# Four recurrent and attention branches, gated merge, output projection, gated feed-forward block

A Trainium2 kernel in Tile, and a series of changes to it. Each change is traced through the code, then its result is given.

Input rows are transposed on `PE` into three chunks `xh` and `xl`, a rounded part and its remainder, and `dense` multiplies them by weights split the same way, with three matmuls per contraction step in a PSUM bank. `wissue` streams the weights in `plan` order through the rotating `wr` and, for most entries, `wh` and `wl` buffers, and `wget` by default runs it two entries ahead of use. Each branch is a pair of generators, a projection `P_*` and a mixer `M_*`, which `weave` interleaves; `merge` then gates the branch output and passes partial sums through the DRAM tiles `mx_d`. Most large tiles share tag `T` with 19 slots, and a slot is taken at a tile's first write. Semaphores are derived from the tile accesses, and `pinned` additionally keeps chosen instructions in program order.

## The inputs

The reference program's inputs, by name, type and shape:

~~~text
x_prompt: float32 [1, 1024, 1024]
x_sample: float32 [1, 64, 1024]
cache_fox_k: float32 [1, 1, 1024, 8, 64]
cache_fox_v: float32 [1, 1, 1024, 8, 64]
cache_fox_logf: float32 [1, 1, 1024, 8]
state_mlstm_c: float32 [1, 1, 4, 64, 128]
state_mlstm_n: float32 [1, 1, 4, 64]
state_mlstm_m: float32 [1, 1, 4]
state_hgrn_s: float32 [1, 1, 4, 128, 128]
state_rglru_h: float32 [1, 1, 512]
state_rglru_conv: float32 [1, 1, 3, 512]
state_ffn_conv: float32 [1, 1, 2, 2048]
w_in: float32 [1, 1024, 6160]
b_in: float32 [1, 6160]
ml_norm_g: float32 [1, 512]
hg_norm_g: float32 [1, 512]
hg_lb_logits: float32 [1, 512]
rg_conv_w: float32 [1, 4, 512]
rg_conv_b: float32 [1, 512]
rg_w_a: float32 [1, 8, 64, 64]
rg_b_a: float32 [1, 512]
rg_w_x: float32 [1, 8, 64, 64]
rg_b_x: float32 [1, 512]
rg_lambda: float32 [1, 512]
w_mg: float32 [1, 4, 1024, 1024]
b_mg: float32 [1, 4, 1024]
w_br: float32 [1, 4, 512, 1024]
w_out: float32 [1, 1024, 1024]
ln1_g: float32 [1, 1024]
ln1_b: float32 [1, 1024]
w_ff_gate: float32 [1, 1024, 2048]
w_ff_up: float32 [1, 1024, 2048]
ff_conv_w: float32 [1, 3, 2048]
ff_conv_b: float32 [1, 2048]
w_ff_down: float32 [1, 2048, 1024]
ln2_g: float32 [1, 1024]
ln2_b: float32 [1, 1024]
~~~

## The kernel

This version passes the check below. Parts that the changes do not touch are left out, as marked.

~~~python
import math
from contextlib import ExitStack
import concourse.bass as bass
import concourse.tile as tile
from concourse import mybir
from concourse.masks import make_identity
from concourse._compat import with_exitstack
F32 = mybir.dt.float32
F32R = mybir.dt.float32r
BF16 = mybir.dt.bfloat16
U32 = mybir.dt.uint32
AF = mybir.ActivationFunctionType
OP = mybir.AluOpType
AX = mybir.AxisListType
PSUM = bass.MemoryType.PSUM
DRAM = bass.MemoryType.DRAM
P = 128
D = 1024
TP = 1024
TS = 64
T = TP + TS
NT = 9
CH = ((0, 384), (384, 384), (768, 320))
BIG = 1e30
TINY = 1e-30
ALPHA = 2.0 ** 0.25
NSLOT = 19
FGRP = ((0, 1), (2, 3), (4, 5), (6, 7), (8, 9), (10, 11), (12, 13, 14, 15))
ML_Q, ML_K, ML_V, ML_O, ML_I, ML_F = 0, 256, 512, 1024, 1536, 1540
FX_Q, FX_K, FX_V, FX_F = 1544, 2056, 2568, 3080
HG_F, HG_I, HG_Q, HG_G = 3088, 3600, 4112, 4624
RG_X, RG_G = 5136, 5648
PK_NG = 48
PK_HG = 52
PK_LB = 56
PK_CW = 60
PK_CB = 76
PK_BA = 80
PK_BX = 84
PK_LAM = 88
PK_SC = 92
PK_H0 = 104
PK1 = 108
PK_MG = 0
PK_FW = 32
PK_FB = 80
PK1B = 96
PK2 = 128
def bcol(c):
    if c < 1536:
        return c // P
    if c < 3080:
        return 12 + (c - 1544) // P
    return 24 + (c - 3088) // P
def tw(tt):
    return P if tt < 8 else TS
@with_exitstack
def trunk_kernel(ctx: ExitStack, tc: tile.TileContext, I, O, dbg=None):
    nc = tc.nc
    PE, V, S, G, SP = nc.tensor, nc.vector, nc.scalar, nc.gpsimd, nc.sync
    cp = ctx.enter_context(tc.tile_pool(name="cp", bufs=1))
    xp_ = ctx.enter_context(tc.tile_pool(name="xp", bufs=1))
    wp = ctx.enter_context(tc.tile_pool(name="wp", bufs=2))
    tp = ctx.enter_context(tc.tile_pool(name="tp", bufs=NSLOT))
    ps1 = ctx.enter_context(tc.tile_pool(name="ps1", bufs=2, space=PSUM))
    dp = ctx.enter_context(tc.tile_pool(name="dp", bufs=1, space=DRAM))
    uid = [0]
    temps = [None, None]
    def pinned(ins, on=True):
        if on:
            tc.keep_in_program_order(ins)
    def phase(s):
        if temps[0] is not None:
            temps[0].close()
        temps[0] = ExitStack()
        temps[1] = temps[0].enter_context(tc.tile_pool(name="sp" + s, bufs=3))
    ctx.callback(lambda: temps[0].close())
    phase("0")
    def nm(s):
        uid[0] += 1
        return f"{s}_{uid[0]}"
    def slot(shape=(P, T), dt=F32, s="t"):
        return tp.tile(list(shape), dt, tag="T", name=nm(s))
    def small(shape, s, bufs=3, dt=F32):
        return temps[1].tile(list(shape), dt, tag=s, name=nm(s), bufs=bufs)
    def bank(tag, n=512):
        return ps1.tile([P, n], F32, tag=tag, name=nm("ps" + tag))
    def const(shape, s, dt=F32):
        return cp.tile(list(shape), dt, tag=s, name=s)
# ... lines 90 to 126 left out
    def xtiles(s):
        for c, (n0, n) in enumerate(CH):
            xh[c] = xp_.tile([P, 8, n], F32R, tag=f"xh{c}", name=nm(s + "h"))
            xl[c] = xp_.tile([P, 8, n], F32R, tag=f"xl{c}", name=nm(s + "l"))
    def xsplit(src, tt):
        w = tw(tt)
        c, o = divmod(tt * P, 384)
        for kq in range(2):
            pt = bank("d" if kq else "m")
            p3 = pt.rearrange("p (a b) -> p a b", a=4)
            for j in range(4):
                k = 4 * kq + j
                PE.transpose(p3[:, j, 0:w], src[0:w, k * P:(k + 1) * P], ident[0:w, 0:w])
            hv = xh[c][:, 4 * kq:4 * kq + 4, o:o + w]
            S.activation(hv, p3[:, :, 0:w], AF.Copy)
            V.tensor_sub(xl[c][:, 4 * kq:4 * kq + 4, o:o + w], p3[:, :, 0:w], hv.bitcast(F32))
    def xsrc(tt):
        return I["x_prompt"][0, tt * P:(tt + 1) * P, :] if tt < 8 else I["x_sample"][0]
    plan = []
    def win(c0):
        return I["w_in"][0, :, c0:c0 + P].rearrange("(k p) c -> p k c", p=P)
    def plan_cons(m):
        for kind, e in (("mg", 0), ("mg", 1), ("mg", 2), ("mg", 3), ("mg", 4), ("mg", 5), ("br", 0), ("br", 2),
                        ("mg", 6), ("mg", 7), ("br", 4), ("br", 6)):
            wide = P if kind == "mg" else 2 * P
            plan.append(((kind, m, e), I["w_" + kind][0, m, :, e * P:e * P + wide].rearrange(
                "(k p) c -> p k c", p=P), 1024 // wide))
# ... lines 154 to 186 left out
    def wissue(upto, pin=False):
        while wptr[0] <= min(upto, len(plan) - 1):
            key, ap, a = plan[wptr[0]]
            raw = wp.tile([P, a, 1024 // a], F32, tag="wr", name=nm("wr"), bufs=2)
            pinned(SP.dma_start(raw, ap), pin)
            if key[0] == "out" and (key[1] == 1 or key[2] == 3):
                h = slot([P, a, 1024 // a], F32R, "woh")
                l = slot([P, a, 1024 // a], F32R, "wol")
            elif key[0] == "fd" and key[1] in FGRP[-1][:3]:
                j = key[1] - FGRP[-1][0]
                if j == 0:
                    wlast.extend(xp_.tile([P, 3, 1024], F32R, tag=t, name=nm("wd")) for t in ("xh0", "xl0"))
                h, l = wlast[0][:, j:j + 1, :], wlast[1][:, j:j + 1, :]
            else:
                h = wp.tile([P, a, 1024 // a], F32R, tag="wh", name=nm("wh"), bufs=3)
                l = wp.tile([P, a, 1024 // a], F32R, tag="wl", name=nm("wl"), bufs=3)
            G.tensor_scalar(h, raw, 1.0, 1.0, OP.mult, OP.mult)
            V.tensor_sub(l, raw, h.bitcast(F32))
            wtiles[key] = (h, l)
            wptr[0] += 1
    def wget(key, ahead=2):
        wissue(wpos[key] + ahead)
        return wtiles.pop(key)
    def mm3(ps, pairs):
        n = len(pairs)
        for i, (wh, wl, mh, ml) in enumerate(pairs):
            PE.matmul(ps, wh, mh, start=i == 0, stop=False)
            PE.matmul(ps, wh, ml, start=False, stop=False)
            PE.matmul(ps, wl, mh, start=False, stop=i == n - 1)
    def mm2(ps, pairs):
        n = len(pairs)
        for i, (w, mh, ml) in enumerate(pairs):
            PE.matmul(ps, w, mh, start=i == 0, stop=False)
            PE.matmul(ps, w, ml, start=False, stop=i == n - 1)
    def addup(dst, al, ps):
        V.scalar_tensor_tensor(dst, dst, al, ps[0:64], OP.mult, OP.add)
        V.tensor_tensor(dst, dst, ps[64:128], OP.add)
    def dense(key, evict, tag="d"):
        wh, wl = wget(key)
        for c, (n0, n) in enumerate(CH):
            ps = bank(tag)
            mm3(ps[:, :n], [(wh[:, k, :], wl[:, k, :], xh[c][:, k, :], xl[c][:, k, :]) for k in range(8)])
            evict(c, n0, n, ps[:, :n])
            yield
    def run(*gens):
        for g in gens:
            for _ in g:
                pass
    def chain(*gens):
        for g in gens:
            yield from g
    def weave(a, na, b, nb):
        live = [True, True]
        done = [0, 0]
        while live[0] or live[1]:
            i = 0 if live[0] and (not live[1] or done[0] * nb <= done[1] * na) else 1
            try:
                next((a, b)[i])
                done[i] += 1
            except StopIteration:
                live[i] = False
# ... lines 248 to 251 left out
    pk2r = slot([P, P], F32, "pk2r")
    xt = {}
    def xload(*tts):
        for tt in tts:
            xt[tt] = slot([P, D], F32, "xt")
            pinned(SP.dma_start(xt[tt][0:tw(tt)], xsrc(tt)))
    xload(0)
    wissue(0, True)
    xload(1, 2)
    wissue(1, True)
    xload(3, 4, 5)
    for dst, src in (
            (0, I["b_in"][0, 0:1536]), (12, I["b_in"][0, 1544:3080]), (24, I["b_in"][0, 3088:6160]),
            (PK_NG, I["ml_norm_g"][0]), (PK_HG, I["hg_norm_g"][0]), (PK_LB, I["hg_lb_logits"][0]),
            (PK_CW, I["rg_conv_w"][0].rearrange("a b -> (a b)")), (PK_CB, I["rg_conv_b"][0]),
            (PK_BA, I["rg_b_a"][0]), (PK_BX, I["rg_b_x"][0]), (PK_LAM, I["rg_lambda"][0]),
            (PK_SC, I["state_rglru_conv"][0, 0].rearrange("a b -> (a b)")), (PK_H0, I["state_rglru_h"][0, 0])):
        n = src.shape[0] // P
        pinned(SP.dma_start(pkr[dst:dst + n, :], src.rearrange("(r p) -> r p", p=P)))
    xload(6, 7, 8)
    for tt in range(3):
        xsplit(xt[tt], tt)
    pt = bank("s", 1024)
    PE.transpose(pt[:, 0:PK1], pkr[0:PK1, :], ident[0:PK1, 0:PK1])
    V.tensor_copy(pk, pt[:, 0:PK1])
    for dst, src in ((PK_MG, I["b_mg"][0].rearrange("a b -> (a b)")),
                     (PK_FW, I["ff_conv_w"][0].rearrange("a b -> (a b)")), (PK_FB, I["ff_conv_b"][0]),
                     (PK1B, I["state_ffn_conv"][0, 0].rearrange("a b -> (a b)"))):
        n = src.shape[0] // P
        pinned(SP.dma_start(pk2r[dst:dst + n, :], src.rearrange("(r p) -> r p", p=P)))
    PE.transpose(pt[:, 512:512 + PK2], pk2r[0:PK2, :], ident)
    V.tensor_copy(pk2, pt[:, 512:512 + PK2])
    def bc(c0):
        return pk[:, bcol(c0):bcol(c0) + 1]
    def log1p(dst, u, shape, s):
        w = small(shape, s + "w", 1)
# ... lines 288 to 333 left out
    zr_d = dp.tile([16, T], F32, name="zr_d")
    ls_d = dp.tile([16, T], F32, name="ls_d")
    cr_d = dp.tile([8, T], F32, name="cr_d")
    cc_d = dp.tile([8, TP], F32, name="cc_d")
    mr_d = dp.tile([4, T], F32, name="mr_d")
    me_d = dp.tile([8, 9], F32, name="me_d")
    mx_d = [[dp.tile([P, T], F32, name=f"mx_d{i}_{e}") for e in range(8)] for i in range(3)]
    def gate_rows():
        w16r = small([P, 8, 16], "w16r", 1)
        pinned(SP.dma_start(w16r[:, :, 0:8], I["w_in"][0, :, ML_I:ML_I + 8].rearrange("(k p) c -> p k c", p=P)))
        pinned(SP.dma_start(w16r[:, :, 8:16], I["w_in"][0, :, FX_F:FX_F + 8].rearrange("(k p) c -> p k c", p=P)))
        b16 = small([16, 1], "b16", 1)
        pinned(SP.dma_start(b16[0:8, :], I["b_in"][0, ML_I:ML_I + 8].rearrange("(p o) -> p o", o=1)))
        pinned(SP.dma_start(b16[8:16, :], I["b_in"][0, FX_F:FX_F + 8].rearrange("(p o) -> p o", o=1)))
        w48 = small([P, 8, 48], "w48", 1, F32R)
        wz = small([P, 8, 16], "wz", 1)
        V.memset(wz, 0.0)
        V.tensor_copy(w48[:, :, 16:32], wz)
        V.tensor_copy(w48[:, :, 0:16], w16r)
        V.tensor_sub(w48[:, :, 32:48], w16r, w48[:, :, 0:16].bitcast(F32))
        z = slot([16, T], F32, "z16")
        for c, (n0, n) in enumerate(CH):
            ps = bank("m")
            for k in range(8):
                PE.matmul(ps[0:48, :n], w48[:, k, :], xh[c][:, k, :], start=k == 0, stop=False)
                PE.matmul(ps[0:48, :n], w48[:, k, :], xl[c][:, k, :], start=False, stop=k == 7)
            S.activation(z[:, n0:n0 + n], ps[32:48, :n], AF.Identity, bias=b16)
            V.tensor_tensor(z[:, n0:n0 + n], ps[0:16, :n], z[:, n0:n0 + n], OP.add)
        SP.dma_start(zr_d, z)
        W = T // 8
        zz = small([P, W], "zz", 1)
        SP.dma_start(zz, zr_d.rearrange("r (g c) -> (r g) c", g=8))
        u = small([P, W], "zu", 1)
        S.activation(u, zz, AF.Abs)
        S.activation(u, u, AF.Exp, scale=-1.0)
        ll = small([P, W], "zll", 1)
        log1p(ll, u, [P, W], "lpz")
        V.scalar_tensor_tensor(ll, zz, 0.0, ll, OP.min, OP.subtract)
        SP.dma_start(ls_d.rearrange("r (g c) -> (r g) c", g=8), ll)
# ... lines 373 to 406 left out
    def ml_rows():
# ... lines 408 to 417 left out
        F = slot([4, T], F32, "mlF")
# ... lines 419 to 446 left out
        yield
        V.memset(mcol, 0.0)
        for j, src in enumerate((ii, gr, m)):
            pt = bank("m")
            p3 = pt[:, 0:36].rearrange("p (t h) -> p t h", t=9)
            for tt in range(NT):
                PE.transpose(p3[0:tw(tt), tt, :], src[:, tt * P:tt * P + tw(tt)], ident[0:4, 0:4])
            V.tensor_copy(mcol[:, 0:8, 4 * j:4 * j + 4], p3[:, 0:8, :])
            V.tensor_copy(mcol[0:TS, 8, 4 * j:4 * j + 4], p3[0:TS, 8, :])
            yield
    y_d = [[dp.tile([P, T], F32, name=f"y_d{m}_{j}") for j in range(3)] for m in range(4)]
    ylast = {}
    tails = []
    def flush(n=1):
        for t in tails[:n]:
            t()
        del tails[:n]
    ths = {}
    def yput(m, j, y):
        if j < 3:
            SP.dma_start(y_d[m][j], y)
        else:
            ylast[m] = y
    def gates(m, es):
        for e in es:
            th = slot([P, T], F32, "th")
            b = bhalf[:, m * 8 + e:m * 8 + e + 1]
            def ev(c, n0, n, ps, th=th, b=b):
                S.activation(th[:, n0:n0 + n], ps, AF.Tanh, bias=b, scale=0.5)
            ths[m, e] = th
            yield from dense(("mg", m, e), ev)
    def merge(m, it):
        res = []
        yh, yl = [], []
        g4 = gates(m, (4, 5))
        while tails:
            next(g4)
            flush()
        for j in range(4):
            if j < 3:
                y = slot(s="yr")
                SP.dma_start(y, y_d[m][j])
            else:
                y = ylast[m]
            h = slot([P, T], F32R, "yh")
            l = slot([P, T], F32R, "yl")
            S.activation(h, y, AF.Copy)
            V.tensor_sub(l, y, h.bitcast(F32))
            yh.append(h)
            yl.append(l)
        def br(e):
            wh, wl = wget(("br", m, e))
            for g in range(2):
                th = ths.pop((m, e + g))
                if it > 0:
                    prev = slot([P, T], F32, "prev")
                    SP.dma_start(prev, mx_d[it - 1][e + g])
                for c, (n0, n) in enumerate(CH):
                    ps = bank("m")
                    mm3(ps[:, :n], [(wh[:, k, g * P:(g + 1) * P], wl[:, k, g * P:(g + 1) * P],
                                     yh[k][:, n0:n0 + n], yl[k][:, n0:n0 + n]) for k in range(4)])
                    V.scalar_tensor_tensor(th[:, n0:n0 + n], th[:, n0:n0 + n], 1.0, ps[:, :n], OP.add, OP.mult)
                if it > 0:
                    G.tensor_tensor(th, th, prev, OP.add)
                if it < 3:
                    SP.dma_start(mx_d[it][e + g], th)
                else:
                    res.append(th)
        run(g4)
        br(0)
        br(2)
        run(gates(m, (6, 7)))
        br(4)
        br(6)
        return res
    SEG = ((0, TP, 3, 0), (TP, TS, TP + 6, TP + 3))
    wab = {}
    stD = const([P, 8, 4], "stD")
    def prep_rg():
        raw = slot([P, 4, 2, P], F32, "wabr")
        G.memset(raw, 0.0)
        for gi, nme in enumerate(("rg_w_a", "rg_w_x")):
            for b in range(2):
                r = slice(64 * b, 64 * b + 64)
                SP.dma_start(raw[r, :, gi, r],
                             I[nme][0].rearrange("(u b) d e -> b d u e", b=2)[b])
        h = slot([P, 4, 2, P], F32R, "wabh")
        G.tensor_scalar(h, raw, 1.0, 1.0, OP.mult, OP.mult)
        l = slot([P, 4, 2, P], F32R, "wabl")
        V.tensor_sub(l, raw, h.bitcast(F32))
        wab["h"], wab["l"] = h, l
    st = {}
    def P_D(u):
        xp = slot([P, TP + TS + 6], F32, "xp")
        V.memset(xp[:, 0:3], 0.0)
        V.tensor_copy(xp[:, TP + 3:TP + 6], pk[:, PK_SC + u:PK_SC + 12:4])
        b = bc(RG_X + u * P)
        def ev(c, n0, n, ps):
            n1 = min(n, TP - n0)
            S.activation(xp[:, 3 + n0:3 + n0 + n1], ps[:, 0:n1], AF.Identity, bias=b)
            if n1 < n:
                S.activation(xp[:, TP + 6:TP + 6 + TS], ps[:, n1:n], AF.Identity, bias=b)
        dx = dense(("in", RG_X + u * P), ev)
        gg = slot(s="gg")
        bg = bc(RG_G + u * P)
        def ev2(c, n0, n, ps):
            S.activation(gg[:, n0:n0 + n], ps, AF.Identity, bias=bg)
        dg = dense(("in", RG_G + u * P), ev2)
        if u:
            yield from dx
        else:
            for _ in range(2):
                next(dx)
                yield
                next(dg)
                yield
            next(dx)
            yield
        if u == 0:
            prep_rg()
        uc = slot(s="uc")
        for o, n, _, a in SEG:
            V.tensor_scalar(uc[:, o:o + n], xp[:, a:a + n], pk[:, PK_CW + u:PK_CW + u + 1],
                            pk[:, PK_CB + u:PK_CB + u + 1], OP.mult, OP.add)
            for j in range(1, 4):
                V.scalar_tensor_tensor(uc[:, o:o + n], xp[:, a + j:a + j + n],
                                       pk[:, PK_CW + 4 * j + u:PK_CW + 4 * j + u + 1],
                                       uc[:, o:o + n], OP.mult, OP.add)
        V.tensor_copy(stD[:, 2:5, u], xp[:, TP:TP + 3])
        V.tensor_copy(stD[:, 5:8, u], xp[:, T + 3:T + 6])
        if u:
            next(dg)
            yield
        uh = slot(dt=F32R, s="uh")
        S.activation(uh, uc, AF.Copy)
        ul = slot(dt=F32R, s="ul")
        V.tensor_sub(ul, uc, uh.bitcast(F32))
        yield from dg
        st["D", u] = uc, uh, ul, gg
    def M_D(u):
        uc, uh, ul, gg = st.pop(("D", u))
        gates = []
        for gi, pb in ((0, PK_BA), (1, PK_BX)):
            gt = slot(s="gt")
            for c, (n0, n) in enumerate(CH):
                ps = bank("m")
                mm3(ps[:, :n], [(wab["h"][:, u, gi, :], wab["l"][:, u, gi, :], uh[:, n0:n0 + n], ul[:, n0:n0 + n])])
                S.activation(gt[:, n0:n0 + n], ps[:, :n], AF.Sigmoid, bias=pk[:, pb + u:pb + u + 1])
                yield
            gates.append(gt)
        r, ig = gates
        V.tensor_tensor(ig, ig, uc, OP.mult)
# ... lines 599 to 628 left out
    def blk(t, n=34):
        return t.rearrange("p (a b) -> p a b", b=32)[:, 0:n, :]
    def P_C(u):
        z = slot(s="z")
        bf = bc(HG_F + u * P)
        def ev(c, n0, n, ps):
            S.activation(z[:, n0:n0 + n], ps, AF.Identity, bias=bf)
        yield from dense(("in", HG_F + u * P), ev)
        def silu2(dst, j):
            b, bh = bc(j + u * P), bsil[j][:, u:u + 1]
            def evs(c, n0, n, ps):
                t = small([P, 384], "sil", 2)
                S.activation(t[:, :n], ps, AF.Tanh, bias=bh, scale=0.5)
                S.activation(dst[:, n0:n0 + n], ps, AF.Identity, bias=b)
                V.scalar_tensor_tensor(dst[:, n0:n0 + n], t[:, :n], 1.0, dst[:, n0:n0 + n], OP.add, OP.mult)
            return evs
# ... lines 645 to 648 left out
        def evv(c, n0, n, ps):
            S.activation(vT[:, n0:n0 + n], ps, AF.Identity, bias=bi)
# ... lines 651 to 654 left out
    def M_C(u):
# ... lines 656 to 662 left out
        L = slot(s="L")
# ... lines 664 to 701 left out
        EX = small([P, 9, 4, 4], "EX", 2)
# ... lines 703 to 722 left out
        for src, dst, eng in ((vT, vt, 0), (kU, kt, 1)):
            for g0, g1 in ((0, 4), (4, 8), (8, 9)):
# ... lines 725 to 729 left out
                if eng:
                    S.activation(dst[0:w, g0:g1, :], p3[0:w, 0:g1 - g0, :], AF.Copy)
                else:
                    V.tensor_copy(dst[0:w, g0:g1, :], p3[0:w, 0:g1 - g0, :])
                yield
        ot = slot([P, 9, P], s="ot")
        ss = small([P, 9], "ss", 2)
        St = None
        def tail(g0, g1):
            w = tw(g0)
            n = (g1 - g0) * P if w == P else w
            pt = bank("m")
            for c in range(g0, g1):
                pinned(PE.transpose(pt[:, (c - g0) * P:(c - g0) * P + w], ot[0:w, c, :], ident[0:w, 0:w]), c == g0)
            cs = slice(g0 * P, g0 * P + n)
            V.scalar_tensor_tensor(gs[:, cs], pt[:, 0:n], ngh[:, 4 + u:5 + u], gs[:, cs], OP.mult, OP.mult)
            if g1 == NT:
                yput(2, u, gs)
        def scores(tt):
            w = tw(tt)
            nb = w // 32
            t0 = tt * P
            KX = small([P, 4, 4, 32], "KX", 2)
            k4 = kc[:, t0:t0 + w].rearrange("p (j b) -> p j b", b=32)
            V.tensor_tensor(KX[:, 0:nb, 0:nb, :],
                            k4.unsqueeze(1).to_broadcast([P, nb, nb, 32]),
                            EX[:, tt, 0:nb, 0:nb].unsqueeze(3).to_broadcast([P, nb, nb, 32]), OP.mult)
            pA = bank("m")
            for i in range(nb):
                PE.matmul(pA[32 * i:32 * i + 32, 0:w], qc[:, t0 + 32 * i:t0 + 32 * i + 32],
                          KX[:, i, 0:nb, :], start=True, stop=True)
            am = ams[tt % 3]
            V.copy_predicated(am[0:w, 0:w], triL[0:w, 0:w], pA[0:w, 0:w])
            return pA, am
        def flip(tt, pA, am):
            w = tw(tt)
            PE.transpose(pA[0:w, 256:256 + w], am[0:w, 0:w], ident[0:w, 0:w])
            at = small([P, P], "at", 2)
            S.activation(at[0:w, 0:w], pA[0:w, 256:256 + w], AF.Copy)
            return at
        def outs(tt, at, St):
            w = tw(tt)
            t0 = tt * P
            if tt == 8:
                St = small([P, P], "St", 3)
                SP.dma_start(St, I["state_hgrn_s"][0, 0, u])
            po = bank("s", 1024)
            PE.matmul(po[0:w, 0:P], at[0:w, 0:w], vt[0:w, tt, :], start=True, stop=St is None)
            if St is not None:
                PE.matmul(po[0:w, 0:P], qR[:, t0:t0 + w], St, start=False, stop=True)
            PE.matmul(po[:, 512:640], kt[0:w, tt, :], vt[0:w, tt, :], start=True, stop=True)
            V.tensor_copy(ot[0:w, tt, :], po[0:w, 0:P])
            sq = small([P, P], "sq", 1)
            S.activation(sq[0:w], po[0:w, 0:P], AF.Square, accum_out=ss[0:w, tt:tt + 1])
            Sn = small([P, P], "St", 3)
            if St is None:
                V.tensor_copy(Sn, po[:, 512:640])
            else:
                V.scalar_tensor_tensor(Sn, St, eT[:, tt:tt + 1], po[:, 512:640], OP.mult, OP.add)
            if tt >= 7:
                SP.dma_start(O["p_hg_s" if tt == 7 else "s_hg_s"][0, 0, u], Sn)
            if tt in (3, 7, 8):
                g0 = tt // 4 * 4
                sg = ss[0:w, g0:tt + 1]
                V.tensor_scalar(sg, sg, 1.0 / P, 1e-6, OP.mult, OP.add)
                G.tensor_tensor(sg, sg, mhalf[0:w].to_broadcast([w, tt + 1 - g0]), OP.pow)
                V.tensor_tensor(ot[0:w, g0:tt + 1, :], ot[0:w, g0:tt + 1, :],
                                sg.unsqueeze(2).to_broadcast([w, tt + 1 - g0, P]), OP.mult)
            return Sn
        a1 = scores(0)
        for tt in range(NT):
            a0 = a1
            if tt < 8:
                a1 = scores(tt + 1)
            St = outs(tt, flip(tt, *a0), St)
            if tt == 5:
                tail(0, 4)
            yield
        tails.extend((lambda: tail(4, 8), lambda: tail(8, 9)))
    qbd = []
    def P_B(u):
        r0, r1 = slice(0, 64), slice(64, 128)
        k32 = slot(s="fk")
        bk = bc(FX_K + u * P)
        def evk(c, n0, n, ps):
            S.activation(k32[:, n0:n0 + n], ps, AF.Identity, bias=bk)
        yield from dense(("in", FX_K + u * P), evk)
        kks = [slot(dt=F32R, s="fkk") for _ in range(2)]
        for kk, r, q in zip(kks, (r0, r1), (r1, r0)):
            G.tensor_scalar(kk[r], k32[r], 1.0, 1.0, OP.mult, OP.mult)
            V.tensor_sub(kk[q], k32[r], kk[r].bitcast(F32))
        ks = small([P, TS], "fks", 2)
        G.tensor_copy(ks, k32[:, TP:T])
        q32 = slot(s="fq")
        def evq(c, n0, n, ps):
            S.activation(q32[:, n0:n0 + n], ps, AF.Identity, bias=bq8[:, u:u + 1], scale=0.125)
# ... lines 826 to 833 left out
        def evv(c, n0, n, ps):
            S.activation(vT[:, n0:n0 + n], ps, AF.Identity, bias=bv)
        yield from dense(("in", FX_V + u * P), evv)
        st["B", u] = kks, ks, q32, vT
    def flat(ap, u):
        return ap.rearrange("t h d -> t (h d)")[:, u * P:(u + 1) * P]
# ... lines 840 to 852 left out
    def M_B(u):
# ... lines 854 to 880 left out
        def second(i, hh, Pt):
            PT = slot([P, 8, P], s="PT")
            transp(Pt, P, [(j * P, P) for j in range(i + 1)], PT)
            PTs.append(PT)
            if hh:
                full.append((i, PTs[:]))
                PTs.clear()
        def third():
            i, pair = full.pop()
            po = bank("m")
            for j in range(i + 1):
                for h in range(2):
                    PE.matmul(po[64 * h:64 * h + 64, 0:P], vt[:, j, 64 * h:64 * h + 64], pair[h][:, j, :],
                              start=j == 0, stop=j == i)
            S.activation(y[:, i * P:(i + 1) * P], po[:, 0:P], AF.Copy)
        for i in range(8):
            L = (i + 1) * P
# ... lines 898 to 981 left out
        PT = slot([P, 9, P], s="PT")
# ... lines 983 to 992 left out
        yield
    def P_A(u):
        kt = slot(s="mkt")
        bk = bk8[:, u:u + 1]
        def evk(c, n0, n, ps):
            S.activation(kt[:, n0:n0 + n], ps, AF.Identity, bias=bk, scale=0.125)
        yield from dense(("in", ML_K + u * P), evk)
        qt = slot(s="mqt")
        bq = bc(ML_Q + u * P)
        def evq(c, n0, n, ps):
            S.activation(qt[:, n0:n0 + n], ps, AF.Identity, bias=bq)
        yield from dense(("in", ML_Q + u * P), evq)
        vts, sos = [], []
        for hh in range(2):
            c0 = ML_V + (2 * u + hh) * P
            vT = slot(s="mvT")
            b = bc(c0)
            def evv(c, n0, n, ps, vT=vT, b=b):
                S.activation(vT[:, n0:n0 + n], ps, AF.Identity, bias=b)
            yield from dense(("in", c0), evv)
            vt = slot([P, 9, 129], s="mvt")
            G.memset(vt[:, :, 128:129], 1.0)
            for g0, g1 in ((0, 4), (4, 8), (8, 9)):
                w = tw(g0)
                pt = bank("m")
                p3 = pt.rearrange("p (a b) -> p a b", b=P)
                for tt in range(g0, g1):
                    PE.transpose(p3[0:w, tt - g0, :], vT[:, tt * P:tt * P + w], ident)
                V.tensor_copy(vt[0:w, g0:g1, 0:P], p3[0:w, 0:g1 - g0, :])
            vts.append(vt)
        for hh in range(2):
            c0 = ML_O + (2 * u + hh) * P
            so = slot(s="mso")
            b = boh[:, 2 * u + hh:2 * u + hh + 1]
            def evo(c, n0, n, ps, so=so, b=b):
                S.activation(so[:, n0:n0 + n], ps, AF.Tanh, bias=b, scale=0.5)
            yield from dense(("in", c0), evo)
            sos.append(so)
        st["A", u] = kt, qt, vts, sos
    def M_A(u):
        kt, qt, vts, sos = st.pop(("A", u))
        if u == 0:
            S.activation(mcol[:, :, 4:12], mcol[:, :, 4:12], AF.Exp)
            S.activation(mbc[:, 36:72], mbc[:, 36:72], AF.Exp)
        Gbs, aws, nums, mvs, C0s, Cs = [], [], [], [], [], [None, None]
        for hh in range(2):
            h = 2 * u + hh
            Gb = slot(s="mGb")
            SP.dma_start(Gb, mr_d[h:h + 1, :].partition_broadcast(P))
            G.tensor_tensor(Gb[:, 0:TP].rearrange("p (a b) -> p a b", b=P),
                            Gb[:, 0:TP].rearrange("p (a b) -> p a b", b=P),
                            maskU.unsqueeze(1).to_broadcast([P, 8, P]), OP.add)
            G.tensor_tensor(Gb[0:TS, TP:T], Gb[0:TS, TP:T], maskU[0:TS, 0:TS], OP.add)
            aw = small([P, 9], "aw", 2)
            V.tensor_tensor(aw, mcol[:, :, h], mbc[:, 9 * h:9 * h + 9], OP.add)
            S.activation(aw, aw, AF.Exp)
            num = slot([P, 9, 129], s="mnum")
            Gbs.append(Gb)
            aws.append(aw)
            nums.append(num)
            mvs.append(small([P, 9, 2], f"bmv{hh}", 1))
            C = small([P, 129], f"mCs{hh}", 1)
            r = slice(64 * hh, 64 * hh + 64)
            SP.dma_start(C[r, 0:128], I["state_mlstm_c"][0, 0, h])
            SP.dma_start(C[r, 128:129], I["state_mlstm_n"][0, 0, h].rearrange("(p o) -> p o", o=1))
            C0s.append(C)
        yield
        yield
        def first(c):
            w, t0 = tw(c), c * P
            pss, wes = [], []
            for hh in range(2):
                r = slice(64 * hh, 64 * hh + 64)
                ps = bank("m")
                PE.matmul(ps[0:w, 0:w], kt[r, t0:t0 + w], qt[r, t0:t0 + w], start=True, stop=True)
                if hh == 0:
                    PE.transpose(ps[0:w, 256:384], kt[:, t0:t0 + w], ident)
                pss.append(ps)
            kp = small([P, P], "kp", 3)
            for hh in range(2):
                h = 2 * u + hh
                we = small([P, P], "we", 4)
                S.activation(we[0:w, 0:w], Gbs[hh][0:w, t0:t0 + w], AF.Exp, bias=mcol[0:w, c, h:h + 1])
                V.tensor_tensor(we[0:w, 0:w], we[0:w, 0:w], pss[hh][0:w, 0:w], OP.mult)
                V.tensor_scalar(kp[0:w, 64 * hh:64 * hh + 64], pss[0][0:w, 256 + 64 * hh:320 + 64 * hh],
                                aws[hh][0:w, c:c + 1], None, OP.mult)
                wes.append(we)
            return wes, kp
        def second(c, wes, kp):
            w, t0 = tw(c), c * P
            pns = [bank("s", 1024) for _ in range(2)]
            for hh in range(2):
                PE.matmul(pns[hh][0:w, 0:129], wes[hh][0:w, 0:w], vts[hh][0:w, c, :], start=True, stop=True)
            for hh in range(2):
                r = slice(64 * hh, 64 * hh + 64)
                PE.matmul(pns[hh][r, 512:641], kp[0:w, r], vts[hh][0:w, c, :], start=True, stop=True)
            for hh in range(2):
                h = 2 * u + hh
                r = slice(64 * hh, 64 * hh + 64)
                num, vt, C, pn, mv = nums[hh], vts[hh], Cs[hh], pns[hh], mvs[hh]
                if c == 8:
                    C = C0s[hh]
                if C is not None:
                    PE.matmul(pn[0:w, 768:897], qt[r, t0:t0 + w], C[r], start=True, stop=True)
                    it_ = small([P, 129], "mit", 2)
                    S.activation(it_[0:w, :], pn[0:w, 768:897], AF.Copy, scale=mcol[0:w, c, 4 + h:5 + h])
                    V.tensor_tensor(num[0:w, c, :], it_[0:w, :], pn[0:w, 0:129], OP.add)
                else:
                    V.tensor_copy(num[0:w, c, :], pn[0:w, 0:129])
                Cn = small([P, 129], f"mC{hh}", 2)
                if C is None:
                    V.tensor_copy(Cn[r], pn[r, 512:641])
                else:
                    V.scalar_tensor_tensor(Cn[r], C[r], mbc[r, 36 + 9 * h + c:37 + 9 * h + c], pn[r, 512:641],
                                           OP.mult, OP.add)
                Cs[hh] = Cn
                if c >= 7:
                    g = "p" if c == 7 else "s"
# ... lines 1111 to 1131 left out
        def tail(hh, g0, g1):
            h = 2 * u + hh
            num, so = nums[hh], sos[hh]
            w = tw(g0)
            n = (g1 - g0) * P if w == P else w
            pt = bank("m")
            for c in range(g0, g1):
                pinned(PE.transpose(pt[:, (c - g0) * P:(c - g0) * P + w], num[0:w, c, 0:128], ident[0:w, 0:w]),
                       c == g0)
            cs = slice(g0 * P, g0 * P + n)
            zn = small([P, 512], "zn", 2)
            S.activation(zn[:, 0:n], pt[:, 0:n], AF.Copy, scale=ngh[:, h:h + 1])
            V.scalar_tensor_tensor(so[:, cs], so[:, cs], 1.0, zn[:, 0:n], OP.add, OP.mult)
            if g1 == NT:
                yput(0, h, so)
        prev = None
        for c in range(NT):
            flush()
            now = first(c)
            yield
            if c > 0:
# ... lines 1153 to 1157 left out
            yield
        second(NT - 1, *prev)
        yield
        for hh in range(2):
            tails.extend((lambda hh=hh: tail(hh, 4, 8), lambda hh=hh: tail(hh, 8, 9)))
        yield
    def branch(m, Pg, Mg, n, nP, nM, it, ng=4):
        for u in range(1, n):
            weave(Mg(u - 1), nM, Pg(u), nP)
        weave(Mg(n - 1), nM, gates(m, range(4)), 12)
    first = P_D(0)
    for c in range(1, 3):
        next(first)
        for tt in range(3 * c, 3 * c + 3):
            xsplit(xt[tt], tt)
        next(first)
    next(first)
    gate_rows()
    run(first)
    branch(3, P_D, M_D, 4, 6, 10, 0)
    merge(3, 0)
    out_D()
    phase("C")
    weave(chain(fox_rows(), ml_rows()), 10, P_C(0), 12)
    branch(2, P_C, M_C, 4, 12, 19, 1)
    merge(2, 1)
    phase("B")
    run(P_B(0))
    branch(1, P_B, M_B, 4, 9, 23, 2)
    merge(1, 2)
    phase("A")
    run(P_A(0))
    branch(0, P_A, M_A, 2, 18, 21, 3)
    res = merge(0, 3)
    phase("F")
    xtiles("mix")
    mxh, mxl = dict(xh), dict(xl)
    c2 = [t[2].rearrange("p a b -> p (a b)") for t in (xh, xl)]
    mxh[2], mxl[2] = (t[:, 0:2048].rearrange("p (a b) -> p a b", b=256) for t in c2)
    mxs = [c2[k // 4][:, 2048 + k % 4 * P:2048 + k % 4 * P + P] for k in range(8)]
    def mixsplit(h, l, src):
        S.activation(h, src, AF.Copy, scale=0.5)
        V.scalar_tensor_tensor(l, src, 0.5, h.bitcast(F32), OP.mult, OP.subtract)
    for n0 in (0, TP, 384, 768):
        for e in range(8):
            if n0 == TP:
                mixsplit(mxs[e][:, 0:TS], mxs[e][:, TS:P], res[e][:, TP:T])
            else:
                c, n = n0 // 384, min(384, TP - n0)
                mixsplit(mxh[c][:, e, 0:n], mxl[c][:, e, 0:n], res[e][:, n0:n0 + n])
    xtiles("x1")
    def lnb(nme):
        t = slot([P, D], s=nme)
        SP.dma_start(t, I[nme][0].rearrange("(o d) -> o d", o=1).partition_broadcast(P))
        return t
    def norm1(r, w):
        bst = small([P, 2, 6], "lst", 2)
# ... lines 1215 to 1221 left out
        V.tensor_scalar(rs[0:w, 1:2], mv[0:w, 0:1], rs[0:w, 0:1], -1.0, OP.mult, OP.mult)
        return rs
    def norm2(r, w, rs, gb, fast=False):
        S.activation(r[0:w], r[0:w], AF.Identity, bias=rs[0:w, 1:2], scale=rs[0:w, 0:1])
        (V if fast else G).tensor_tensor(r[0:w], r[0:w], gb[0:w], OP.mult)
    def norm3(r, w, bb, eng=V):
        pinned(eng.tensor_tensor(r[0:w], r[0:w], bb[0:w], OP.add))
    seq = (0, 1, 2, 8, 3, 4, 5, 6, 7)
    acc = [None] * NT
    l1g, l1b = None, None
    rss = {}
    for hf in range(2):
        ws = [wget(("out", hf, kk), 0) for kk in range(4)]
        if hf == 1:
            l1g, l1b = lnb("ln1_g"), lnb("ln1_b")
        for i, tt in enumerate(seq):
            w = tw(tt)
            c, o = divmod(tt * P, 384)
            if hf == 0:
                acc[tt] = slot([P, D], s="acc")
                SP.dma_start(acc[tt][0:w], xsrc(tt))
                if tt % 2:
                    wissue(wpos["out", 1, tt // 2])
            ps = bank("s", 1024)[:, 0:512]
            sl = slice(hf * 512, hf * 512 + 512)
            if tt < 8:
                mm3(ps, [(mxh[c][:, k, o:o + w], mxl[c][:, k, o:o + w], ws[k // 2][0][:, k % 2, :],
# ... lines 1249 to 1263 left out
    def ff_gate(f):
# ... lines 1265 to 1268 left out
        def evg(c, n0, n, ps):
            n1 = min(n, TP - n0)
            S.activation(gp[:, 2 + n0:2 + n0 + n1], ps[:, 0:n1], AF.Copy)
            if n1 < n:
                S.activation(gp[:, TP + 4:TP + 4 + TS], ps[:, n1:n], AF.Copy)
        yield from dense(("fg", f), evg)
    def ff_up(f):
        gp = hs[f]
        cv = slot(s="cv")
        for o, n, a in ((0, TP, 0), (TP, TS, TP + 2)):
            V.tensor_scalar(cv[:, o:o + n], gp[:, a:a + n], pk2[:, PK_FW + f:PK_FW + f + 1],
                            pk2[:, PK_FB + f:PK_FB + f + 1], OP.mult, OP.add)
            for j in range(1, 3):
                V.scalar_tensor_tensor(cv[:, o:o + n], gp[:, a + j:a + j + n],
                                       pk2[:, PK_FW + 16 * j + f:PK_FW + 16 * j + f + 1],
                                       cv[:, o:o + n], OP.mult, OP.add)
        V.tensor_copy(stF[:, 0:2, f], gp[:, TP:TP + 2])
        V.tensor_copy(stF[:, 2:4, f], gp[:, T + 2:T + 4])
        S.activation(cv, cv, AF.Gelu_apprx_tanh)
        hh_ = slot([P, T + TS], F32R, "hh")
        hl_ = slot([P, TP], F32R, "hl")
        def evu(c, n0, n, ps):
            V.tensor_tensor(cv[:, n0:n0 + n], cv[:, n0:n0 + n], ps, OP.mult)
            S.activation(hh_[:, n0:n0 + n], cv[:, n0:n0 + n], AF.Copy)
            t = slice(n0, min(n0 + n, TP))
            V.tensor_sub(hl_[:, t], cv[:, t], hh_[:, t].bitcast(F32))
            if n0 + n == T:
                V.tensor_sub(hh_[:, T:T + TS], cv[:, TP:T], hh_[:, TP:T].bitcast(F32))
        yield from dense(("fu", f), evu, "m")
        hs[f] = (hh_, hl_)
    hfs = (slice(0, 512), slice(512, 1024))
    def store(tt, bb, eng=V):
        norm3(acc[tt], tw(tt), bb, eng)
        SP.dma_start(O["y_prompt"][0, tt * P:tt * P + P, :] if tt < 8 else O["y_sample"][0], acc[tt][0:tw(tt)])
    def stats(r, ps, al):
        bst = small([P, 2, 6], "lst", 2)
        mv = small([P, 2], "lmv", 3)
        for hf, sl in enumerate(hfs):
            pinned(V.tensor_tensor(r[:, sl], r[:, sl], ps[:, sl], OP.add))
            pinned(V.bn_stats(bst[:, hf, :], r[:, sl]))
        pinned(V.bn_aggr(mv, bst))
        rs = small([P, 1], "lrs1", 2)
        pinned(V.tensor_scalar(rs, mv[:, 1:2], 1e-5, None, OP.add))
        G.tensor_tensor(rs, rs, mhalf, OP.pow)
        return mv, rs
    def finish(s6, s7, gb, bb):
        for tt, (mv, rs) in ((6, s6), (7, s7)):
            r = acc[tt]
            if tt == 7:
                for sl in hfs:
                    pinned(V.scalar_tensor_tensor(r[:, sl], r[:, sl], mv[:, 0:1], gb[:, sl], OP.subtract, OP.mult))
            for sl in hfs if tt == 7 else (slice(0, D),):
                pinned(V.scalar_tensor_tensor(r[:, sl], r[:, sl], rs, bb[:, sl], OP.mult, OP.add))
                SP.dma_start(O["y_prompt"][0, tt * P:tt * P + P, sl], r[:, sl])
    def ff_down(grp, first, last):
        ws = [wget(("fd", g), 2) for g in grp]
        if last:
# ... lines 1326 to 1382 left out
_INS = ['x_prompt', 'x_sample', 'cache_fox_k', 'cache_fox_v', 'cache_fox_logf', 'state_mlstm_c', 'state_mlstm_n',
# ... lines 1384 to 1387 left out
def _state_outs(g, rows):
    return [(g + "_fox_k", (1, 1, rows, 8, 64)), (g + "_fox_v", (1, 1, rows, 8, 64)),
            (g + "_fox_logf", (1, 1, rows, 8)), (g + "_ml_c", (1, 1, 4, 64, 128)), (g + "_ml_n", (1, 1, 4, 64)),
            (g + "_ml_m", (1, 1, 4)), (g + "_hg_s", (1, 1, 4, 128, 128)), (g + "_rg_h", (1, 1, 512)),
            (g + "_rg_conv", (1, 1, 3, 512)), (g + "_ff_conv", (1, 1, 2, 2048))]
_OUTS = ([("y_prompt", (1, TP, D)), ("y_sample", (1, TS, D))] + _state_outs("p", TP) + _state_outs("s", TS))
def kernel(**inputs):
# ... lines 1395 to 1401 left out
    for name in _INS:
        a = _np.ascontiguousarray(inputs[name])
        arrays[f"in_{name}_dram"] = a
        ins[name] = nc.dram_tensor(f"in_{name}_dram", a.shape, _mybir.dt.from_np(a.dtype), kind="ExternalInput").ap()
    for i, (name, shape) in enumerate(_OUTS):
        dt = _mybir.dt.from_np(_np.dtype("float32"))
        outs[name] = nc.dram_tensor(f"out_{i}_dram", shape, dt, kind="ExternalOutput").ap()
# ... lines 1409 to 1413 left out
~~~

## The check

Each version is built for the chip and then run in the instruction-level simulator with its race detector on. The run must end, and the outputs must be finite and agree with the reference within bounds. A version can fail by a data race (a PSUM bank conflict among them), a semaphore race, a deadlock, NaN or inf, wrong values, a read of memory that it has not written, or a refusal by the build. The simulator fills memory that was never written with NaN and refuses most reads of bytes that still belong to an earlier tile. Tile gives a tile its slot at its first write; tiles of one tag take their slots in the order in which the code first writes them, while other ready work may be reordered; a deadlock over slots is found when the kernel is built.

## Change 1, to the kernel above

~~~diff
--- before.py
+++ after.py
@@ -257,9 +257,7 @@
             pinned(SP.dma_start(xt[tt][0:tw(tt)], xsrc(tt)))
     xload(0)
     wissue(0, True)
-    xload(1, 2)
-    wissue(1, True)
-    xload(3, 4, 5)
+    xload(1, 2, 3, 4, 5)
     for dst, src in (
             (0, I["b_in"][0, 0:1536]), (12, I["b_in"][0, 1544:3080]), (24, I["b_in"][0, 3088:6160]),
             (PK_NG, I["ml_norm_g"][0]), (PK_HG, I["hg_norm_g"][0]), (PK_LB, I["hg_lb_logits"][0]),
@@ -268,6 +266,7 @@
             (PK_SC, I["state_rglru_conv"][0, 0].rearrange("a b -> (a b)")), (PK_H0, I["state_rglru_h"][0, 0])):
         n = src.shape[0] // P
         pinned(SP.dma_start(pkr[dst:dst + n, :], src.rearrange("(r p) -> r p", p=P)))
+    wissue(1, True)
     xload(6, 7, 8)
     for tt in range(3):
         xsplit(xt[tt], tt)
~~~

The startup load order changes: `xload(1, 2, 3, 4, 5)` now runs in one call, and `wissue(1, True)` follows the packed parameter loads into `pkr`. Two things are to be checked: whether `wissue(1, True)` still issues the second entry of `plan` before `dense` asks for it, and whether the pinned loads on `SP` can all get their slots in the new order.

`wissue(0, True)` leaves `wptr[0]` at 1, so the moved `wissue(1, True)` issues exactly entry 1 of `plan`. `first = P_D(0)` is created after all the startup loads, and its first `dense` calls `wget`, which runs `wissue(wpos[key] + ahead)` with `ahead=2` before `wtiles.pop(key)`. Entry 1 is therefore in `wtiles` when it is asked for, and no pop can meet a key that was not issued.

The pinned order on `SP` is now x tile 0, entry 0, x tiles 1 to 5, thirteen loads into `pkr`, entry 1, then x tiles 6 to 8. Every load has its own destination, so no load waits for another over shared bytes, and what is left to check is the slots. `wr` has `bufs=2`, and entry 1 is its second user, so it takes the unused buffer.

Tag `T` has `NSLOT = 19`. Nine `xt` tiles and `pk2r` make ten, and `pkr` counted in makes eleven; the `xt` tiles are still first written in the order 0 to 8. No pinned load waits for a slot that later work must free, so no circle forms.

Verdict: it passes the check.

Result: the version passed the check.

## Change 2, on top of change 1

~~~diff
--- before.py
+++ after.py
@@ -489,7 +489,7 @@
                 y = ylast[m]
             h = slot([P, T], F32R, "yh")
             l = slot([P, T], F32R, "yl")
-            S.activation(h, y, AF.Copy)
+            G.tensor_scalar(h, y, 1.0, 1.0, OP.mult, OP.mult)
             V.tensor_sub(l, y, h.bitcast(F32))
             yh.append(h)
             yl.append(l)
@@ -545,22 +545,7 @@
             S.activation(xp[:, 3 + n0:3 + n0 + n1], ps[:, 0:n1], AF.Identity, bias=b)
             if n1 < n:
                 S.activation(xp[:, TP + 6:TP + 6 + TS], ps[:, n1:n], AF.Identity, bias=b)
-        dx = dense(("in", RG_X + u * P), ev)
-        gg = slot(s="gg")
-        bg = bc(RG_G + u * P)
-        def ev2(c, n0, n, ps):
-            S.activation(gg[:, n0:n0 + n], ps, AF.Identity, bias=bg)
-        dg = dense(("in", RG_G + u * P), ev2)
-        if u:
-            yield from dx
-        else:
-            for _ in range(2):
-                next(dx)
-                yield
-                next(dg)
-                yield
-            next(dx)
-            yield
+        yield from dense(("in", RG_X + u * P), ev)
         if u == 0:
             prep_rg()
         uc = slot(s="uc")
@@ -573,9 +558,13 @@
                                        uc[:, o:o + n], OP.mult, OP.add)
         V.tensor_copy(stD[:, 2:5, u], xp[:, TP:TP + 3])
         V.tensor_copy(stD[:, 5:8, u], xp[:, T + 3:T + 6])
-        if u:
-            next(dg)
-            yield
+        gg = slot(s="gg")
+        bg = bc(RG_G + u * P)
+        def ev2(c, n0, n, ps):
+            S.activation(gg[:, n0:n0 + n], ps, AF.Identity, bias=bg)
+        dg = dense(("in", RG_G + u * P), ev2)
+        next(dg)
+        yield
         uh = slot(dt=F32R, s="uh")
         S.activation(uh, uc, AF.Copy)
         ul = slot(dt=F32R, s="ul")
@@ -744,7 +733,7 @@
             V.scalar_tensor_tensor(gs[:, cs], pt[:, 0:n], ngh[:, 4 + u:5 + u], gs[:, cs], OP.mult, OP.mult)
             if g1 == NT:
                 yput(2, u, gs)
-        def scores(tt):
+        for tt in range(NT):
             w = tw(tt)
             nb = w // 32
             t0 = tt * P
@@ -759,16 +748,9 @@
                           KX[:, i, 0:nb, :], start=True, stop=True)
             am = ams[tt % 3]
             V.copy_predicated(am[0:w, 0:w], triL[0:w, 0:w], pA[0:w, 0:w])
-            return pA, am
-        def flip(tt, pA, am):
-            w = tw(tt)
             PE.transpose(pA[0:w, 256:256 + w], am[0:w, 0:w], ident[0:w, 0:w])
             at = small([P, P], "at", 2)
             S.activation(at[0:w, 0:w], pA[0:w, 256:256 + w], AF.Copy)
-            return at
-        def outs(tt, at, St):
-            w = tw(tt)
-            t0 = tt * P
             if tt == 8:
                 St = small([P, P], "St", 3)
                 SP.dma_start(St, I["state_hgrn_s"][0, 0, u])
@@ -785,8 +767,11 @@
                 V.tensor_copy(Sn, po[:, 512:640])
             else:
                 V.scalar_tensor_tensor(Sn, St, eT[:, tt:tt + 1], po[:, 512:640], OP.mult, OP.add)
-            if tt >= 7:
-                SP.dma_start(O["p_hg_s" if tt == 7 else "s_hg_s"][0, 0, u], Sn)
+            St = Sn
+            if tt == 7:
+                SP.dma_start(O["p_hg_s"][0, 0, u], St)
+            if tt == 8:
+                SP.dma_start(O["s_hg_s"][0, 0, u], St)
             if tt in (3, 7, 8):
                 g0 = tt // 4 * 4
                 sg = ss[0:w, g0:tt + 1]
@@ -794,13 +779,6 @@
                 G.tensor_tensor(sg, sg, mhalf[0:w].to_broadcast([w, tt + 1 - g0]), OP.pow)
                 V.tensor_tensor(ot[0:w, g0:tt + 1, :], ot[0:w, g0:tt + 1, :],
                                 sg.unsqueeze(2).to_broadcast([w, tt + 1 - g0, P]), OP.mult)
-            return Sn
-        a1 = scores(0)
-        for tt in range(NT):
-            a0 = a1
-            if tt < 8:
-                a1 = scores(tt + 1)
-            St = outs(tt, flip(tt, *a0), St)
             if tt == 5:
                 tail(0, 4)
             yield
@@ -1033,7 +1011,7 @@
         if u == 0:
             S.activation(mcol[:, :, 4:12], mcol[:, :, 4:12], AF.Exp)
             S.activation(mbc[:, 36:72], mbc[:, 36:72], AF.Exp)
-        Gbs, aws, nums, mvs, C0s, Cs = [], [], [], [], [], [None, None]
+        Gbs, aws, nums, mvs, Cs = [], [], [], [], [None, None]
         for hh in range(2):
             h = 2 * u + hh
             Gb = slot(s="mGb")
@@ -1050,11 +1028,6 @@
             aws.append(aw)
             nums.append(num)
             mvs.append(small([P, 9, 2], f"bmv{hh}", 1))
-            C = small([P, 129], f"mCs{hh}", 1)
-            r = slice(64 * hh, 64 * hh + 64)
-            SP.dma_start(C[r, 0:128], I["state_mlstm_c"][0, 0, h])
-            SP.dma_start(C[r, 128:129], I["state_mlstm_n"][0, 0, h].rearrange("(p o) -> p o", o=1))
-            C0s.append(C)
         yield
         yield
         def first(c):
@@ -1090,7 +1063,9 @@
                 r = slice(64 * hh, 64 * hh + 64)
                 num, vt, C, pn, mv = nums[hh], vts[hh], Cs[hh], pns[hh], mvs[hh]
                 if c == 8:
-                    C = C0s[hh]
+                    C = small([P, 129], f"mC{hh}", 2)
+                    SP.dma_start(C[r, 0:128], I["state_mlstm_c"][0, 0, h])
+                    SP.dma_start(C[r, 128:129], I["state_mlstm_n"][0, 0, h].rearrange("(p o) -> p o", o=1))
                 if C is not None:
                     PE.matmul(pn[0:w, 768:897], qt[r, t0:t0 + w], C[r], start=True, stop=True)
                     it_ = small([P, 129], "mit", 2)
@@ -1165,12 +1140,11 @@
             weave(Mg(u - 1), nM, Pg(u), nP)
         weave(Mg(n - 1), nM, gates(m, range(4)), 12)
     first = P_D(0)
-    for c in range(1, 3):
+    for c in range(3):
+        if c:
+            for tt in range(3 * c, 3 * c + 3):
+                xsplit(xt[tt], tt)
         next(first)
-        for tt in range(3 * c, 3 * c + 3):
-            xsplit(xt[tt], tt)
-        next(first)
-    next(first)
     gate_rows()
     run(first)
     branch(3, P_D, M_D, 4, 6, 10, 0)
@@ -1186,7 +1160,7 @@
     merge(1, 2)
     phase("A")
     run(P_A(0))
-    branch(0, P_A, M_A, 2, 18, 21, 3)
+    branch(0, P_A, M_A, 2, 18, 23, 3)
     res = merge(0, 3)
     phase("F")
     xtiles("mix")
@@ -1197,7 +1171,7 @@
     def mixsplit(h, l, src):
         S.activation(h, src, AF.Copy, scale=0.5)
         V.scalar_tensor_tensor(l, src, 0.5, h.bitcast(F32), OP.mult, OP.subtract)
-    for n0 in (0, TP, 384, 768):
+    for n0 in (TP, 0, 384, 768):
         for e in range(8):
             if n0 == TP:
                 mixsplit(mxs[e][:, 0:TS], mxs[e][:, TS:P], res[e][:, TP:T])
~~~

`P_D`, the `M_C` loop and the startup split run more serially, `M_A` loads its sample state in `second` under tag `mC{hh}`, `merge` rounds on `G`, and `mixsplit` takes `TP` first. Two things are to be checked: whether two `mC{hh}` slots suffice when `c == 8`, and whether every chunk of `xh` and `xl` is written before `dense` reads it.

For each `hh`, `second` writes one `Cn` under `mC{hh}` per trip, and the state tile at `c == 8` is one more, ten tiles over two slots. In trip 7 the state matmul and the `V.scalar_tensor_tensor` read the `Cn` of trip 6 for the last time. The loaded tile takes that slot in trip 8, and its two DMAs fill all 129 columns of `C[r]`. Trip 8's update reads this `C` in place of the value from `Cs[hh]`, so the new `Cn` can follow into trip 7's slot. Each first write waits only on earlier code, and two slots suffice.

`xsplit` puts tile `tt` into chunk `tt * P // 384`. Tiles 0 to 2 are split before `P_D(0)` exists. In the startup loop, trip 1 splits 3 to 5 and trip 2 splits 6 to 8, each before the `next(first)` whose `dense` step reads that chunk. `gate_rows` and the `RG_G` product come after all three, so every read has its writer ahead of it.

`mixsplit` with `TP` first writes columns 2048 to 2559 of the flattened chunk, apart from `mxh[2]`'s 0 to 2047, so that order is free.

Verdict: it passes the check.

Result: the version passed the check.

## Change 3, on top of change 2

~~~diff
--- before.py
+++ after.py
@@ -1067,9 +1067,9 @@
                     SP.dma_start(C[r, 0:128], I["state_mlstm_c"][0, 0, h])
                     SP.dma_start(C[r, 128:129], I["state_mlstm_n"][0, 0, h].rearrange("(p o) -> p o", o=1))
                 if C is not None:
-                    PE.matmul(pn[0:w, 768:897], qt[r, t0:t0 + w], C[r], start=True, stop=True)
+                    PE.matmul(pn[0:w, 256:385], qt[r, t0:t0 + w], C[r], start=True, stop=True)
                     it_ = small([P, 129], "mit", 2)
-                    S.activation(it_[0:w, :], pn[0:w, 768:897], AF.Copy, scale=mcol[0:w, c, 4 + h:5 + h])
+                    S.activation(it_[0:w, :], pn[0:w, 256:385], AF.Copy, scale=mcol[0:w, c, 4 + h:5 + h])
                     V.tensor_tensor(num[0:w, c, :], it_[0:w, :], pn[0:w, 0:129], OP.add)
                 else:
                     V.tensor_copy(num[0:w, c, :], pn[0:w, 0:129])
@@ -1141,9 +1141,8 @@
         weave(Mg(n - 1), nM, gates(m, range(4)), 12)
     first = P_D(0)
     for c in range(3):
-        if c:
-            for tt in range(3 * c, 3 * c + 3):
-                xsplit(xt[tt], tt)
+        for tt in range(3 * c, 3 * c + 3):
+            xsplit(xt[tt], tt)
         next(first)
     gate_rows()
     run(first)
@@ -1199,7 +1198,7 @@
         (V if fast else G).tensor_tensor(r[0:w], r[0:w], gb[0:w], OP.mult)
     def norm3(r, w, bb, eng=V):
         pinned(eng.tensor_tensor(r[0:w], r[0:w], bb[0:w], OP.add))
-    seq = (0, 1, 2, 8, 3, 4, 5, 6, 7)
+    seq = (8,) + tuple(range(8))
     acc = [None] * NT
     l1g, l1b = None, None
     rss = {}
@@ -1258,16 +1257,14 @@
         V.tensor_copy(stF[:, 0:2, f], gp[:, TP:TP + 2])
         V.tensor_copy(stF[:, 2:4, f], gp[:, T + 2:T + 4])
         S.activation(cv, cv, AF.Gelu_apprx_tanh)
-        hh_ = slot([P, T + TS], F32R, "hh")
-        hl_ = slot([P, TP], F32R, "hl")
         def evu(c, n0, n, ps):
             V.tensor_tensor(cv[:, n0:n0 + n], cv[:, n0:n0 + n], ps, OP.mult)
-            S.activation(hh_[:, n0:n0 + n], cv[:, n0:n0 + n], AF.Copy)
-            t = slice(n0, min(n0 + n, TP))
-            V.tensor_sub(hl_[:, t], cv[:, t], hh_[:, t].bitcast(F32))
-            if n0 + n == T:
-                V.tensor_sub(hh_[:, T:T + TS], cv[:, TP:T], hh_[:, TP:T].bitcast(F32))
         yield from dense(("fu", f), evu, "m")
+        hh_ = slot([P, T + TS], F32R, "hh")
+        G.tensor_scalar(hh_[:, 0:T], cv, 1.0, 1.0, OP.mult, OP.mult)
+        hl_ = slot([P, TP], F32R, "hl")
+        V.tensor_sub(hl_, cv[:, 0:TP], hh_[:, 0:TP].bitcast(F32))
+        V.tensor_sub(hh_[:, T:T + TS], cv[:, TP:T], hh_[:, TP:T].bitcast(F32))
         hs[f] = (hh_, hl_)
     hfs = (slice(0, 512), slice(512, 1024))
     def store(tt, bb, eng=V):
~~~

The state matmul in `M_A` moves to `pn[0:w, 256:385]`, the startup loop also calls `xsplit` for tiles 0 to 2, `seq` starts with tile 8, and `ff_up` builds `hh_` and `hl_` after `dense`. Two things are to be checked: whether `pn[0:w, 0:129]` stays valid after that `start=True` matmul, and whether the repeated `xsplit` calls leave `xh` and `xl` correct.

`pn` is `bank("s", 1024)`, two 2 KiB banks that meet at column 512, so 0:129 and 256:385 share the first bank. By the Trainium skill's PSUM page a starting matmul clears written bits and keeps data. The 0:129 product is one start-stop matmul, so the clearing alone loses nothing.

At `c == 8`, `w` is 64. The `wes[hh][0:w, 0:w]` matmul has its stationary rows on partitions 0 to 63; with `hh` at 1, `qt[r, t0:t0 + w]` has them on 64 to 127. Both are 64 by 64 and write partitions 0 to 63 of that bank. The PSUM page forbids two row tiles of one tiling mode in one bank quadrant together and leaves the ordering to software. The state matmul depends on `qt` and on `C`, which a DMA fills; neither comes from the first product, and a later place in the `PE` queue is no wait.

The startup loop rewrites chunk 0 from the same `xt` tiles before the first `next(first)`, with equal values, so that place holds. The two matmuls in `M_A(0)` race, before the new `seq` or `ff_up` is reached.

Verdict: it fails with a data race.

Result: the version failed with a data race.

~~~text
PsumBankConflict: PSUM bank conflict (core 0): PE WRITE(pss_1918_12234) and the earlier PE WRITE(pss_1918_12234) both use PSUM bank 4, partitions 0-31, and nothing orders them: the earlier instruction is PE instruction #7894 and engine PE is only synchronized with PE instructions through #7868. PSUM collision: two Tensor Engine matmuls from different row tiles (stationary operands at SBUF partitions 0 and 64, tiling mode 64x64) write the same PSUM bank quadrant (partitions 0-63 and 0-63) without ordering. The PE array runs different row tiles of one tiling mode concurrently; on trn2 this is NRT error 1004 (PSUM_COLLISION) at 4 or more fp32 columns per matmul and silently wrong sums at 1-2 columns. Order the two with a semaphore wait, or put them on different banks. (neuron-cc's scheduler fences such pairs, in a pass concourse does not run; Tile serializes the accesses to each PSUM bank.)
[cut]
~~~
